# A change to a kernel

A Trainium2 kernel in raw Bass. Each change is traced through the code before it is run; then its result is given, and at the end why.

## The inputs

From the reference program:

~~~python
D_MODEL = 2048
BATCH = 1
SEQ = 256
DEPTH = 1
CHUNK = 64
RET_WIDTH = D_MODEL // 2
RET_HEADS = 8
RET_HEAD_DIM = RET_WIDTH // RET_HEADS
SSM_WIDTH = D_MODEL - RET_WIDTH
SSM_GROUP = 16
SSM_GROUPS = SSM_WIDTH // SSM_GROUP
SSM_STATE = 64
D_FF = -(-8 * D_MODEL // (3 * 256)) * 256
IN_WIDTH = 4 * RET_WIDTH + SSM_WIDTH
ROPE_BASE = 10000.0
EPS = 1e-6
kernel_name = "hybrid_retention_s5_block"
_drawn_inputs = setup_inputs
def setup_inputs(seed: int = 0) -> dict:
    key = jax.random.key(seed)
    ks = jax.random.split(key, 24)
    f32 = jnp.float32
    L = DEPTH
    def nrm(k, shape, scale):
        return jax.random.normal(k, shape, f32) * scale
    def gain(k, shape):
        return 1.0 + 0.02 * jax.random.normal(k, shape, f32)
    n = jnp.arange(SSM_STATE, dtype=f32)
    return {
        "x": nrm(ks[0], (BATCH, SEQ, D_MODEL), 1.0),
        "norm_mix_g": gain(ks[1], (L, D_MODEL)),
        "w_in": nrm(ks[2], (L, D_MODEL, IN_WIDTH), D_MODEL ** -0.5),
        "ret_gn_g": gain(ks[3], (L, RET_WIDTH)),
        "ssm_a_re": -0.5 + 0.01 * nrm(ks[4], (L, SSM_GROUPS, SSM_STATE), 1.0),
        "ssm_a_im": math.pi * n + 0.01 * nrm(ks[5], (L, SSM_GROUPS, SSM_STATE), 1.0),
        "ssm_log_dt": jax.random.uniform(ks[6], (L, SSM_GROUPS), f32, math.log(1e-3), math.log(1e-1)),
        "ssm_b_re": nrm(ks[7], (L, SSM_GROUPS, SSM_STATE, SSM_GROUP), (2 * SSM_GROUP) ** -0.5),
        "ssm_b_im": nrm(ks[8], (L, SSM_GROUPS, SSM_STATE, SSM_GROUP), (2 * SSM_GROUP) ** -0.5),
        "ssm_c_re": nrm(ks[9], (L, SSM_GROUPS, SSM_GROUP, SSM_STATE), (2 * SSM_STATE) ** -0.5),
        "ssm_c_im": nrm(ks[10], (L, SSM_GROUPS, SSM_GROUP, SSM_STATE), (2 * SSM_STATE) ** -0.5),
        "ssm_d": nrm(ks[11], (L, SSM_WIDTH), 1.0),
        "ssm_w_glu": nrm(ks[12], (L, SSM_WIDTH, SSM_WIDTH), SSM_WIDTH ** -0.5),
        "ssm_b_glu": nrm(ks[13], (L, SSM_WIDTH), 0.01),
        "ssm_out_g": gain(ks[14], (L, SSM_WIDTH)),
        "w_out": nrm(ks[15], (L, D_MODEL, D_MODEL), D_MODEL ** -0.5),
        "norm_ffn_g": gain(ks[16], (L, D_MODEL)),
        "w_gate": nrm(ks[17], (L, D_MODEL, D_FF), D_MODEL ** -0.5),
        "w_up": nrm(ks[18], (L, D_MODEL, D_FF), D_MODEL ** -0.5),
        "w_down": nrm(ks[19], (L, D_FF, D_MODEL), D_FF ** -0.5),
        "norm_final_g": gain(ks[20], (D_MODEL,)),
    }
def setup_inputs(seed=0):
    import zlib
    import numpy as np
    out = dict(_drawn_inputs(seed))
    spreads = {}
    factors = {'norm_mix_g': 2.801,
     'ret_gn_g': 54.652,
     'ssm_a_re': 200.0,
     'ssm_b_glu': 45.616,
     'ssm_out_g': 100.96,
     'norm_ffn_g': 18.974,
     'norm_final_g': 23.685,
     'ssm_a_im': 44.008,
     'ssm_log_dt': 45.848,
     'ssm_b_re': 61.48,
     'ssm_b_im': 60.192,
     'ssm_c_re': 60.696,
     'ssm_c_im': 61.384}
    for name, (base, spread) in spreads.items():
        noise = np.random.default_rng([zlib.crc32(name.encode()), seed]).standard_normal(out[name].shape)
        drawn = base * np.exp(spread * noise) if base else spread * noise
        out[name] = __import__('jax').numpy.asarray(drawn.astype(out[name].dtype))
    for name, factor in factors.items():
        out[name] = (out[name] * factor).astype(out[name].dtype)
    return out
~~~

## The kernel

This version passes the check below. Parts that the changes do not touch are left out, as marked.

~~~python
from contextlib import ExitStack
import numpy as np
import concourse.bass as bass
from concourse import mybir
P = 128
D_MODEL = 2048
SEQ = 256
TOK = SEQ // P
CHUNK = 64
HEADS = 8
HEAD_DIM = 128
RET_W = D_MODEL // 2
# ... lines 13 to 16 left out
NCOL = 512
# ... lines 18 to 20 left out
SEEN = SEQ + P
# ... lines 22 to 24 left out
CK = 2 * NCOL
# ... lines 26 to 29 left out
N_OUT = 16
GLU0 = N_IN
RET0 = GLU0 + N_GLU
SSM0 = RET0 + N_OUT
FFN0 = SSM0 + N_OUT
FG = D_FF // NCOL
# ... lines 36 to 42 left out
V_MIX, V_FFN, V_BGLU, V_OUTG, V_RETG, V_SGN, V_TURN, V_COUNT = 0, 16, 32, 40, 48, 56, 58, 59
N_VEC = V_COUNT + 32
VEC_COLS = 128
PAR_COL = VEC_COLS + 2 * SEQ
X_IN = VEC_COLS + 3 * GROUPS + KB * SEQ
# ... lines 48 to 82 left out
Y1T_MM = (69, 72, 74, 76)
Y1T_OUT = (73, 76, 78, 80)
Y1T_AT = (79, 84)
GLU_ORDER = ((0, 0), (1, 0), (0, 1), (1, 1), (2, 0), (2, 1), (3, 0), (3, 1))
GLU_END = (3, 4, 6, 8)
SIDE_FIRST = (GLU0 + 3, GLU0 + 4)
# ... lines 89 to 94 stand in the diff
LAST_SUM = ((1, 0), (1, 0), (1, 1), (1, 1), (1, 2), (1, 3), (1, 2), (1, 3), (0, 0))
LAST_BANK = (6, 0, 7, 1, 2)
OUT_PARTS = ((0, slice(0, 1024)), (0, slice(1024, 2048)),
             (1, slice(768, 1024)), (1, slice(1024, 1536)), (1, slice(1536, 2048)))
ACT_PART = slice(0, 768)
def build(nc, A, out):
# ... lines 101 to 112 left out
    def sem(name):
        return ctx.enter_context(nc.semaphore(name))
    with ctx:
# ... lines 116 to 118 left out
        actA_hi = sb("actA_hi", [P, 8, SEQ], F32R)
        actA_lo = sb("actA_lo", [P, 8, SEQ], F32R)
        m = overlay(
            [("actB_hi", [P, 8, SEQ], F32R), ("actB_lo", [P, 8, SEQ], F32R)],
            [("ffT_hi", [P, 4, SEQ], F32R), ("ffT_lo", [P, 4, SEQ], F32R), ("ff_act", [P, TOK, NCOL], F32)],
        )
        actB_hi, actB_lo, ffT_hi, ffT_lo, ff_act = (m[k] for k in ("actB_hi", "actB_lo", "ffT_hi", "ffT_lo", "ff_act"))
        m = overlay([("x2", [P, TOK, D_MODEL], F32)],
                    [("state", [P, GROUPS, NCH], F32), ("swapped", [P, GROUPS, NCH], F32)],
                    [("below_kT", [P, GROUPS, NCH], F32), ("kT", [P, HEADS, SEQ], F32)],
                    [("warm", [P, NCOL], F32)])
        x2, state, swapped, kT, warm = (m[k] for k in ("x2", "state", "swapped", "kT", "warm"))
        m = overlay([("qT", [P, HEADS, SEQ], F32)], [("ff_turned", [P, 4, TOK, 4, 32], F32), ("ff_moved", [P, TOK, 4, 4, 32], F32)], [("u_tok", [P, TOK, 1024], F32)],
                    [("cosA", [P, HALF, NCH], F32), ("sinA", [P, HALF, NCH], F32)])
        qT, u_tok, cosA, sinA = m["qT"], m["u_tok"], m["cosA"], m["sinA"]
# ... lines 134 to 141 stand in the diff
            [("below_cosB", [P, TOK, RET_W], F32), ("cosB", [P, HALF, NCH], F32), ("sinB", [P, HALF, NCH], F32)],
            [("below_y1", [P, TOK, RET_W], F32), ("y1", [P, 2, LOC, HB, 2, CH], F32)],
            [("x_tok", [P, TOK, D_MODEL], F32)],
            [("g_final", [P, D_MODEL], F32)],
        )
        v, sg, uT, x_tok, g_final = (m[k] for k in ("v", "sg", "uT", "x_tok", "g_final"))
        cos, sin, y1 = (cosA, m["cosB"]), (sinA, m["sinB"]), m["y1"]
        m = overlay(
# ... lines 150 to 155 left out
            [("below_y1B_hi_room", [P, VEC_COLS], F32), ("y1B_hi", [P, 4, SEQ], F32R), ("y1B_lo", [P, 4, SEQ], F32R), ("between", [P, 8, SEQ], F32),
             ("y1A_hi", [P, 4, SEQ], F32R), ("y1A_lo", [P, 4, SEQ], F32R)],
            [("below_h2B_hi_room", [P, VEC_COLS], F32), ("h2B_hi", [P, 8, SEQ], F32R), ("h2B_lo", [P, 8, SEQ], F32R)],
# ... lines 159 to 162 left out
        vec = x_in[:, 0:N_VEC]
# ... lines 164 to 166 left out
        m = overlay(
            [("b_im", [P, GROUPS, CH], F32), ("above_b_im", [P, 2, GROUPS, CH], F32), ("b_re", [P, GROUPS + 1, CH], F32),
             ("c", [P, 2, GROUPS, CH], F32), ("pr", [P, LOC + 1, GROUPS], F32), ("pi", [P, LOC + 1, GROUPS], F32)],
            [("qs", [P, TOK, NCOL], F32), ("qr", [P, TOK, NCOL], F32), ("rot", [P, TOK, NCOL], F32)],
            [("zT", [P, 8, SEQ], F32), ("sqT", [P, 8, SEQ], F32), ("y1T", [P, 8, SEQ], F32)],
# ... lines 172 to 202 left out
        ps = ctx.enter_context(nc.psum_tensor("ps", [P, 8, NCOL], F32))
        R_MIX, R_SSM, R_FFN, R_FIN = range(4)
        u_dram = nc.dram_tensor("u_scratch", (RET_W, SEQ), F32, kind="Internal").ap()
        k_dram = nc.dram_tensor("k_scratch", (NB, 2, P, KPAD * CH), F32, kind="Internal").ap()
        d_raw = [sem(f"d_raw{i}") for i in range(RAW)]
        d_xT = [sem(f"d_xT{i}") for i in range(KB // 2)]
        d_uTst = [sem(f"d_uTst{i}") for i in range(2)]
        d_u = [sem(f"d_u{i}") for i in range(2)]
        d_xtok = [sem(f"d_xtok{i}") for i in range(TOK)]
        d_b, d_c = sem("d_b"), sem("d_c")
        d_swap_back = [sem(f"d_swap_back{i}") for i in range(2)]
        d_dec = [sem(f"d_dec{i}") for i in range(2)]
        d_ktab = [sem(f"d_ktab{i}") for i in range(TBUF)]
        d_kst = [sem(f"d_kst{i}") for i in range(2)]
        d_rope, d_dsk, d_ident, d_xres, d_gfin, d_out = (sem(n) for n in (
            "d_rope", "d_dsk", "d_ident", "d_xres", "d_gfin", "d_out"))
        names = (
            "first_high high_done low_done pe_done xh_ready xl_ready proj_free dve_step pool_step angles_ready turn_step decays_ready scanned state_ready "
            "const_ready warm_ready table_ready c_ready ss_ready rstd_mix_ready rstd_ssm_ready rstd_ffn_ready rstd_fin_ready dt_ready trig_in_ready "
            "trig_ready pow_ready uT_mm u_copied cl_ready wb_ready wb0_ready wb_mm k_mm wbT_ready "
            "kpsum_free kst_ready r8_ready b_pad_ready v_mm v_free qr_ready qk_mm qk_free score_mm sT_ready head_mm out_free "
            "bn_ready rret_ready ret_ready retT_mm ret_hi ret_lo y_mm y1_ready zero_ready vt_ready vT_mm y1T_mm y1T_ready y1T_hi_ready y1T_lo_ready sig_ready "
            "zT_ready sqT_ready ssm_hi ssm_lo sq_added ssq_mm ssq_ready cols_added last_added h2_mm h2_hi h2_lo x2_sq silu_ready ff_ready "
# ... lines 226 to 231 stand in the diff
            first = VEC_COLS + SEQ * kb + (3 * GROUPS if kb >= 2 else 0)
            return slice(first, first + SEQ)
        def in_col(n):
            return IN_COLS[n // GRP]
        def chunk_source(n):
            if n < GLU0:
                c, k = in_col(n), 2 * (n % GRP)
                w = A["w_in"]
            elif n < RET0:
                pair, half_ = GLU_ORDER[n - GLU0]
                return A["ssm_w_glu"][4 * P * half_:4 * P * (half_ + 1), SEQ * pair:SEQ * (pair + 1)
                                      ].rearrange("(b p) n -> p b n", p=P)
            elif n < SSM0:
                c, k = (n - RET0) // 4, 2 * ((n - RET0) % 4)
                w = A["w_out"]
            elif n < FFN0:
                c, k = (n - SSM0) // 4, 8 + 2 * ((n - SSM0) % 4)
# ... lines 249 to 252 left out
            return w[k * P:(k + 2) * P, c * NCOL:(c + 1) * NCOL].rearrange("(b p) n -> p b n", p=P)
        def h2(kb, part):
            if kb < 8:
                return (actA_hi, actA_lo)[part][:, kb, :]
            return (h2B_hi, h2B_lo)[part][:, kb - 8, :]
        def act_block(kb, part):
            if kb < 8:
                return (actA_hi, actA_lo)[part][:, kb, :]
            return (actB_hi, actB_lo)[part][:, kb - 8, :]
# ... lines 262 to 264 left out
            return slice(BG * b, BG * (b + 1))
        raw2 = raw[:].rearrange("p s (b n) -> p s b n", b=2)
        raw4 = raw[:].rearrange("p s (b n) -> p s b n", b=4)
        kst_w = kst[:].rearrange("p u h (d c) -> p u h d c", c=CH)
        def state_half(h):
            at = slice(HALF * h, HALF * (h + 1))
# ... lines 271 to 276 stand in the diff
        def flat(x):
            return x.rearrange("p g k -> p (g k)")
        @block.sync
        def _(sp):
            def load(n, src, turn=None):
                slot = n % RAW
                if turn is not None:
                    sp.wait_ge(S["low_done"], turn * TURN + (n - RAW + 1))
                elif n >= RAW:
# ... lines 286 to 295 stand in the diff
                else:
                    sp.wait_ge(S["sT_ready"], h - 1)
                sp.dma_start(dec[:, h % 2], A["decay"][h]).then_inc(d_dec[h % 2], 16)
            def before(n):
                if n < KB // 2:
                    at = slice((0, PAR_COL)[n] if n < 2 else x_cols(2 * n).start, x_cols(2 * n + 1).stop)
                    sp.dma_start(x_in[:, at], A["x_in"][:, at]).then_inc(d_xT[n], 16)
                for t in range(TOK):
                    if n == 8 + 2 * t:
                        sp.dma_start(x_tok[:, t], A["x_tok"][:, t]).then_inc(d_xtok[t], 16)
                if n == 9:
                    sp.dma_start(ident[:], A["ident"]).then_inc(d_ident, 16)
                if n == 11:
                    sp.dma_start(b_re[:, 0:GROUPS], A["bc"][:, 0]).then_inc(d_b, 16)
                    sp.dma_start(b_im[:], A["bc"][:, 1]).then_inc(d_b, 16)
                if n == 17:
                    sp.dma_start(c_tab[:], A["bc"][:, 2:4]).then_inc(d_c, 16)
                if n == 19:
                    sp.dma_start(dsk[:], A["dsk"]).then_inc(d_dsk, 16)
                    sp.dma_start(eye16[:], A["eye16"]).then_inc(d_dsk, 16)
                if n == LAST_V_AT + 6:
                    sp.wait_ge(S["vT_mm"], NB)
                    sp.dma_start(rope[:], A["rope"]).then_inc(d_rope, 16)
                for h in range(HEADS):
                    if n == DECAY_LOAD[h]:
                        load_decay(h)
                if n == GLU0 + 9:
                    sp.wait_ge(S["y1T_mm"], 4)
                    sp.wait_ge(S["score_mm"], HEADS)
                    sp.dma_start(x2[:], A["x_tok"]).then_inc(d_xres, 16)
            for n in range(LOOP0):
# ... lines 327 to 332 stand in the diff
                for c in range(TURN):
                    if c < 2 * GRP:
                        w = A["w_gate"] if c < GRP else A["w_up"]
                        k = 2 * (c % GRP)
                        src = w[k * P:(k + 2) * P, bass.ds((j + 1) * NCOL, NCOL)]
                    else:
                        col, k = divmod(c - 2 * GRP, 2)
                        src = A["w_down"][bass.ds(j * (4 * P) + 2 * k * P, 2 * P), col * NCOL:(col + 1) * NCOL]
# ... lines 341 to 348 stand in the diff
                load(TAIL0 + c, A["w_down"][row:row + 2 * P, col * NCOL:(col + 1) * NCOL]
                     .rearrange("(b p) n -> p b n", p=P))
            for i, (t, at) in enumerate(OUT_PARTS):
                sp.wait_ge(S["fin_ready"], i + 1)
                sp.dma_start(out[:, t, at], x_gain[:, t, at]).then_inc(d_out, 16)
            sp.wait_ge(d_out, 16 * (len(OUT_PARTS) + 1))
        @block.scalar
        def _(act):
            def high(n, turn=None, at=None):
# ... lines 358 to 366 left out
                if turn is None and n == 0:
                    nc.scalar.activation(w_hi[:, 0, 0:NCOL], raw[:, 0, 0:NCOL], ACT.Copy).then_inc(S["first_high"], 1)
                    nc.scalar.activation(w_hi[:, 0, NCOL:], raw[:, 0, NCOL:], ACT.Copy).then_inc(S["high_done"], 1)
                    return
                nc.scalar.activation(w_hi[:, s % SPL], raw[:, s % RAW], ACT.Copy).then_inc(S["high_done"], 1)
            def xh(r):
                act.wait_ge(d_xT[r], 16)
                for kb in (2 * r, 2 * r + 1):
                    nc.scalar.activation(act_block(kb, 0), x_in[:, x_cols(kb)], ACT.Copy, scale=vec[:, V_MIX + kb:V_MIX + kb + 1]
# ... lines 376 to 378 left out
            nc.scalar.activation(half[:, 0:1], warm[:, 0:1], ACT.Copy).then_inc(S["table_ready"], 1)
            def ret_out(p):
                act.wait_ge(S["head_mm"], 2 * p + 2)
                nc.scalar.activation(ret[:, 2 * p:2 * p + 2].rearrange("p h s -> p (h s)"), ps[:, 7],
                                     ACT.Copy).then_inc(S["out_free"], 1)
            def turn_table(h, step):
                c, s = flat(cos[h][:]), flat(sin[h][:])
                if step == 0:
                    act.wait_ge(S["angles_ready"], h + 1)
                    ins = nc.scalar.activation(s, c, ACT.Sin, scale=vec[:, V_TURN:V_TURN + 1])
                else:
                    act.wait_ge(S["turn_step"], 4 * h + step)
                    if step == 1:
                        ins = nc.scalar.activation(c, c, ACT.Sin, scale=3.1415925)
                    elif step == 2:
                        ins = nc.scalar.activation(c, c, ACT.Square, scale=float(np.sqrt(2.0)))
                    else:
                        act.wait_ge(S["const_ready"], 1)
                        ins = nc.scalar.activation(c, c, ACT.Identity, bias=ones[:], scale=-1.0)
                ins.then_inc(S["turn_step"], 1)
            def qk_evac(i):
# ... lines 400 to 403 left out
                nc.scalar.activation(dst.rearrange("p (a b) s -> p a (b s)", a=2), ps[:, 4:6], ACT.Copy
                                     ).then_inc(S["qk_free"], 1)
            def side(n):
                gi, r = divmod(n - 4 - (GRP - 1), GRP)
# ... lines 408 to 414 left out
                if n == 24:
                    act.wait_ge(d_c, 16)
                    for x, scale in ((0, vec[:, V_SGN + 1:V_SGN + 2]), (1, -1.0)):
                        c_flat = c_tab[:, x].rearrange("p g c -> p (g c)")
                        nc.scalar.activation(c_flat, c_flat, ACT.Copy, scale=scale).then_inc(S["c_ready"], 1)
                if n == 8:
                    act.wait_ge(S["trig_in_ready"], 1)
                    nc.scalar.activation(scr[:, 6], scr[:, 4], ACT.Sin).then_inc(S["trig_ready"], 1)
                    nc.scalar.activation(scr[:, 7], scr[:, 4], ACT.Sin, scale=0.5).then_inc(S["trig_ready"], 1)
# ... lines 424 to 426 left out
                if 0 <= evac < len(IN_COLS):
# ... lines 428 to 432 left out
                    for t in range(TOK):
                        src = ps[:, 2 * (gi % 2) + t]
                        scale = rstd[:, R_MIX, t:t + 1]
                        half_ = (c % 2) * NCOL
                        if c >= 8:
                            dst, func = u_tok[:, t, half_:half_ + NCOL], ACT.Copy
                        elif c >= 6:
                            dst, func = sg[:, t, half_:half_ + NCOL], ACT.Silu
                        elif c >= 4:
                            dst, func = v[:, t, half_:half_ + NCOL], ACT.Copy
                        else:
                            dst, func = qs[:, t], ACT.Copy
# ... lines 445 to 450 left out
                        nc.scalar.activation(dst, src, func, scale=scale).then_inc(S["proj_free"], 1)
                for h in range(2):
                    if n == U_TR[h] + 4:
                        act.wait_ge(S["uT_mm"], h + 1)
                        nc.scalar.activation(uT[:, 4 * h:4 * h + 4].rearrange("p (a b) s -> p a (b s)", a=2),
                                             ps[:, 4:6], ACT.Copy).then_inc(S["u_copied"], 1)
                for b in range(NB):
                    if n == WB_AT[b]:
# ... lines 459 to 462 left out
                        nc.scalar.activation(wb[b % 3][:, :, 0], b_re[:, s5_group(b)], ACT.Copy
                                             ).then_inc(S["wb0_ready"], 1)
                    if n == TR_AT[b] + 4:
# ... lines 466 to 468 left out
                        nc.scalar.activation(wbT[:, b % 2].rearrange("p (a g) s -> p a (g s)", a=2), ps[:, 4:6],
                                             ACT.Copy).then_inc(S["wbT_ready"], 1)
                    if n == (V_AT + (LAST_V_AT,))[b + 1] + 4:
# ... lines 472 to 474 left out
                        for x, to in enumerate((state, swapped)):
                            nc.scalar.activation(to[:, s5_group(b), 1:],
                                                 ps[:, 6, 2 * P * x:2 * P * (x + 1)].rearrange("p (g k) -> p g k", g=BG)
                                                 [:, :, 0:NCH - 1], ACT.Copy).then_inc(S["v_free"], 1)
                    if n == V_AT[b] + 4:
# ... lines 480 to 483 left out
                        nc.scalar.activation(vt[:, :, 0:P], sums, ACT.Copy).then_inc(S["vt_ready"], 1)
                        nc.scalar.activation(vt[:, :, P:], sums[:, :, 0:STATE], ACT.Copy).then_inc(S["vt_ready"], 1)
                    if n == K_AT[b] + 4:
# ... lines 487 to 491 left out
                        nc.scalar.activation(kst_w[:, b % 2, :, LOC - 1:], ps[:, K_BANK[b], 0:2 * P]
                                             .rearrange("p (h d c) -> p h d c", h=2, c=CH), ACT.Copy
# ... lines 494 to 501 left out
                for h in range(2):
                    if 0 <= n - TURN_AT[h] < 4:
                        turn_table(h, n - TURN_AT[h])
                    if n == DECAYS_AT[h]:
# ... lines 506 to 510 left out
                        nc.scalar.activation(decays[:, :, 1:], scr[:, 0, HALF * h:HALF * (h + 1)].unsqueeze(2)
                                             .to_broadcast([P, HALF, NCH - 1]), ACT.Copy
# ... lines 513 to 520 left out
                for h in range(2):
                    if n == Y1T_AT[h]:
                        act.wait_ge(S["y1T_ready"], 4 * h + 4)
                        act.wait_ge(S["y_mm"], NB)
                        nc.scalar.activation(y1T_parts[h][0][:], y1T[:, 4 * h:4 * h + 4], ACT.Copy
                                             ).then_inc(S["y1T_hi_ready"], 1)
                    if n == RET_TR[h] + 4:
                        ret_high(h)
                for p in range(4):
                    if n == GLU0 + GLU_END[p] + 3:
                        glu_pair(p)
                    if p % 2 and n == GLU0 + GLU_END[p] + 4:
# ... lines 533 to 540 stand in the diff
                if r == 0:
                    act.wait_ge(S["cl_ready"], NB)
                src = ps[:, (7, 6)[h]].rearrange("p (j q a k) -> p a j q k", j=4, q=4, a=TOK)
                dst = y1T[:, 4 * h:4 * h + 4].rearrange("p q (a j k) -> p a j q k", a=TOK, j=LOC)
                for a in range(TOK):
                    nc.scalar.activation(dst[:, a, 4 * part:4 * part + 4], src[:, a], ACT.Copy
                                         ).then_inc(S["y1T_ready"], 1)
            def glu_pair(p):
                act.wait_ge(S["pe_done"], GLU0 + GLU_END[p])
                for j in range(2):
                    c8 = 2 * p + j
                    nc.scalar.activation(zT[:, c8], ps[:, 2 * (p % 2) + j, 0:SEQ], ACT.Sigmoid,
                                         bias=vec[:, V_BGLU + c8:V_BGLU + c8 + 1]).then_inc(S["sig_ready"], 1)
            def glu_half(q):
# ... lines 555 to 557 left out
                for c in range(4):
                    c8 = 4 * q + c
                    nc.scalar.activation(actB_hi[:, c8], zT[:, c8], ACT.Copy,
                                         scale=vec[:, V_OUTG + c8:V_OUTG + c8 + 1]).then_inc(S["ssm_hi"], 1)
            def ret_high(q):
                for p in (2 * q, 2 * q + 1):
                    act.wait_ge(S["retT_mm"], p + 1)
                    for h in range(2):
                        nc.scalar.activation(actA_hi[:, 2 * p + h], ps[:, 4 + p, SEQ * h:SEQ * (h + 1)], ACT.Copy,
# ... lines 567 to 577 stand in the diff
                for t in range(TOK):
                    if c or t:
                        act.wait_ge(S["x2_sq"], 2 * c + t)
                    nc.scalar.activation(sqT[:, 0:2].rearrange("p a s -> p (a s)"),
                                         x2[:, t, NCOL * c:NCOL * (c + 1)], ACT.Square,
                                         accum_out=ss4[:, 0, c, t:t + 1]).then_inc(S["x2_sq"], 1)
# ... lines 584 to 589 left out
                else:
                    high(n)
                    side(n)
            def silu(chunks):
                act.wait_ge(S["pe_done"], chunks)
                for t in range(TOK):
                    nc.scalar.activation(ff_act[:, t], ps[:, t], ACT.Silu, scale=rstd[:, R_FFN, t:t + 1]
                                         ).then_inc(S["silu_ready"], 1)
            def ffT_high(count):
                act.wait_ge(d_moved, count * MOVED)
                nc.scalar.activation(turned_view(ffT_hi[:]), moved_view, ACT.Copy
                                     ).then_inc(S["ffT_hi_ready"], 1)
            act.wait_ge(S["rstd_ffn_ready"], 1)
            silu(FFN0 + GRP)
            for n in range(FFN0 + GRP + 4, LOOP0 + SPL):
                high(n)
            def turn(j, last=False):
# ... lines 607 to 613 stand in the diff
                    if last and c == 2 * GRP + 8:
                        act.wait_ge(S["ffT_mm"], 1)
                        nc.scalar.activation(ffE_hi[:].rearrange("p (a b) s -> p a (b s)", a=2), ps[:, 0:2], ACT.Copy
                                             ).then_inc(S["ffT_hi_ready"], 1)
            with act.Fori(0, FG - 2) as j:
                turn(j)
# ... lines 620 to 622 left out
            for i, (t, at) in enumerate(LAST_ORDER):
# ... lines 624 to 627 left out
                nc.scalar.activation(y1T[:, 0:2].rearrange("p a s -> p (a s)")[:, 0:at.stop - at.start],
                                     x2[:, t, at], ACT.Square, scale=D_MODEL ** -0.5,
# ... lines 630 to 633 left out
            nc.scalar.activation(x_gain[:, 1, at], x_gain[:, 1, at], ACT.Copy, scale=rstd[:, R_FIN, 1:2]
# ... lines 635 to 638 left out
        def _(dve):
# ... lines 640 to 655 left out
            def xl(r):
                dve.wait_ge(S["xh_ready"], 2 * r + 2)
                for kb in (2 * r, 2 * r + 1):
                    last = gain_low(act_block(kb, 1), x_in[:, x_cols(kb)], V_MIX + kb, act_block(kb, 0))
                last.then_inc(S["xl_ready"], 1)
            def gain_low(dst, src, at, hi):
                return stt(dst, src, vec[:, at:at + 1], hi.bitcast(F32), ALU.mult, ALU.subtract)
# ... lines 663 to 691 left out
            def s5_params():
# ... lines 693 to 710 left out
                sgn = vec[:, V_SGN:V_SGN + 1]
# ... lines 712 to 716 left out
            def s5_powers(done):
# ... lines 718 to 729 left out
                link(ts(pi[:].rearrange("p d g -> p (d g)"), pi[:].rearrange("p d g -> p (d g)"),
                        vec[:, V_SGN:V_SGN + 1], None, ALU.mult))
# ... lines 732 to 759 left out
            def angle_table(h):
# ... lines 761 to 765 left out
                link(tt(c[:], scr[:, 2, HALF * h:HALF * (h + 1)].unsqueeze(2).to_broadcast([P, HALF, NCH]),
                        vec[:, V_COUNT:V_COUNT + NCH].unsqueeze(1).to_broadcast([P, HALF, NCH]), ALU.mult))
# ... lines 768 to 855 left out
            def glu_half(q):
# ... lines 857 to 861 left out
                for c in range(4 * q, 4 * q + 4):
                    gain_low(actB_lo[:, c], zT[:, c], V_OUTG + c, actB_hi[:, c]).then_inc(S["ssm_lo"], 1)
            def ret_low(q):
                for p in (2 * q, 2 * q + 1):
                    dve.wait_ge(S["ret_hi"], 2 * p + 2)
                    for h in range(2):
                        gain_low(actA_lo[:, 2 * p + h], ps[:, 4 + p, SEQ * h:SEQ * (h + 1)], V_RETG + 2 * p + h,
                                 actA_hi[:, 2 * p + h]).then_inc(S["ret_lo"], 1)
            def h2_low(c):
                for k in range(4):
# ... lines 872 to 879 stand in the diff
                dve.wait_ge(S["pe_done"], RET0 + 4 * (c + 1))
                cols = x2[:, :, NCOL * c:NCOL * (c + 1)]
                b0 = 2 * (c % 2)
                tt(cols, ps[:, b0:b0 + 2], cols, ALU.add).then_inc(S["cols_added"], 1)
            def out_col_ssm(c):
                if c == 0:
                    dve.wait_ge(S["rstd_ssm_ready"], 1)
                dve.wait_ge(S["pe_done"], SSM0 + 4 * (c + 1))
                dve.wait_ge(S["cols_added"], c + 1)
                for t in range(TOK):
                    cols = x2[:, t, NCOL * c:NCOL * (c + 1)]
                    last = stt(cols, ps[:, 2 * (c % 2) + t], rstd[:, R_SSM, t:t + 1], cols, ALU.mult, ALU.add)
                last.then_inc(S["cols_added"], 1)
            def ff(count, chunks):
                dve.wait_ge(S["pe_done"], chunks)
                dve.wait_ge(S["silu_ready"], count * 2)
                for t in range(TOK):
                    last = stt(ff_act[:, t], ps[:, 2 + t], rstd[:, R_FFN, t:t + 1], ff_act[:, t], ALU.mult, ALU.mult)
                last.then_inc(S["ff_ready"], 1)
            def turn_blocks(count, moved):
# ... lines 900 to 906 stand in the diff
                                               x[:, t].rearrange("p (k b j) -> p k b j", k=4, b=4))
                last.then_inc(S["turned"], 1)
            def ffT_low(count):
                dve.wait_ge(S["ffT_hi_ready"], count)
                tt(turned_view(ffT_lo[:]), moved_view,
                   turned_view(ffT_hi[:]).bitcast(F32), ALU.subtract).then_inc(S["ffT_lo_ready"], 1)
            def down_col(chunks, before, c):
                dve.wait_ge(S["pe_done"], chunks)
                dve.wait_ge(S["cols_added"], before)
                b0 = 6 - 2 * (c % 2)
                cols = x2[:, :, NCOL * c:NCOL * (c + 1)]
                tt(cols, ps[:, b0:b0 + 2], cols, ALU.add).then_inc(S["cols_added"], 1)
            def side(n):
# ... lines 920 to 970 left out
                        tt(sqT[:, 0:k], sqT[:, 0:k], sqT[:, k:2 * k], ALU.add).then_inc(S["sq_added"], 1)
                if n == RET0 + SQUARES_AT + 5:
                    dve.wait_ge(S["ssq_mm"], 1)
                    ts(ss[:, R_SSM], ps[:, 4, 0:TOK], 1 / RET_W, EPS, ALU.mult, ALU.add).then_inc(S["ssq_ready"], 1)
                c, r = divmod(n - (RET0 + 7), 4)
                if r == 0 and 0 <= c < 4:
# ... lines 977 to 985 stand in the diff
            for n in range(LOOP0 + SPL):
                if n < KB // 2:
                    xl(n)
                if n in SIDE_FIRST_LOW:
                    side(n)
                    low(n)
                else:
                    low(n)
                    side(n)
            def turn(j, last=False):
                for c in range(SPL, TURN + SPL):
                    low(None, turn=j, at=LOOP0 + c)
                    if c == GRP + SPL + 4:
                        ffT_low(j + 1)
                    if c == 2 * GRP + 3:
                        ff(j + 2, j * TURN + (LOOP0 + 2 * GRP))
                    if not last and c == 2 * GRP + 4:
                        turn_blocks(j + 2, (j + 1) * MOVED)
                    if last and c == 2 * GRP + 8:
                        dve.wait_ge(S["ffT_hi_ready"], FG)
                        tt(ffE_lo[:].rearrange("p (a b) s -> p a (b s)", a=2), ps[:, 0:2],
                           ffE_hi[:].rearrange("p (a b) s -> p a (b s)", a=2).bitcast(F32), ALU.subtract
                           ).then_inc(S["ffT_lo_ready"], 1)
                    if c >= 2 * GRP + 5 and c % 2:
                        col = (c - 2 * GRP - 5) // 2
                        down_col(j * TURN + (LOOP0 + 2 * GRP + 2 * col + 2), j * 4 + (col + 5), col)
# ... lines 1012 to 1014 left out
            def add_col(col):
                at = slice(NCOL * col, NCOL * (col + 1))
                dve.wait_ge(S["pe_done"], TAIL0 + 2 * col + 2)
                dve.wait_ge(S["cols_added"], 4 * (FG - 1) + col + 5)
                for t in range(TOK):
                    tt(x2[:, t, at], ps[:, 6 - 2 * (col % 2) + t], x2[:, t, at], ALU.add
                       ).then_inc(S["last_added"], 1)
            def gain_col(col):
                at = slice(NCOL * col, NCOL * (col + 1))
                dve.wait_ge(S["last_added"], 2 * col + 2)
                tt(x_gain[:, :, at], x2[:, :, at], g_final[:, at].unsqueeze(1).to_broadcast([P, TOK, NCOL]),
                   ALU.mult).then_inc(S["gain_done"], 1)
            def add_part(i):
                t, at = LAST_ORDER[i]
                dve.wait_ge(S["last_mm"], i - 3)
                if i == 4:
                    dve.wait_ge(S["cols_added"], 4 * FG + 4)
                tt(x2[:, t, at], ps[:, LAST_BANK[i - 4], 0:at.stop - at.start], x2[:, t, at], ALU.add
                   ).then_inc(S["last_added"], 1)
            def gain_part(i):
                t, at = LAST_ORDER[i]
                dve.wait_ge(S["last_added"], i + 1)
                tt(x_gain[:, t, at], x2[:, t, at], g_final[:, at], ALU.mult).then_inc(S["gain_done"], 1)
# ... lines 1038 to 1068 left out
        def _(pool):
# ... lines 1070 to 1075 left out
            def rsqrt(dst, src, ready, width=TOK):
                tt(dst, src, half[:, 0:width], ALU.pow).then_inc(ready, 1)
# ... lines 1078 to 1145 left out
            pool.wait_ge(S["ssq_ready"], 1)
# ... lines 1147 to 1169 left out
        def _(pe):
# ... lines 1171 to 1175 left out
            def column_chunk(n, s, blocks, banks, first, last):
                parts = [(k, t, slice(NCOL * k, NCOL * (k + 1)), slice(P * t, P * (t + 1))) for k in range(2) for t in range(TOK)]
# ... lines 1178 to 1183 left out
            def chunk_by_kinds(n, blocks, banks, first, last):
                s = n % SPL
                parts = [(k, t, slice(NCOL * k, NCOL * (k + 1)), slice(P * t, P * (t + 1))) for k in range(2) for t in range(TOK)]
# ... lines 1187 to 1206 left out
            def act_pair(kb):
                return [(act_block(kb + k, 0), act_block(kb + k, 1)) for k in range(2)]
            def h2_pair(kb):
                return [(h2(kb + k, 0), h2(kb + k, 1)) for k in range(2)]
            def ff_pair(hi, lo, kb):
                return [(hi[:, kb + k], lo[:, kb + k]) for k in range(2)]
            def u_transposes(h):
# ... lines 1214 to 1219 left out
                for blk in range(4 * h, 4 * h + 4):
                    for t in range(TOK):
                        at = (blk % 2) * SEQ
                        o = ps[:, 4 + blk // 2 % 2, at:at + SEQ].rearrange("p (j a k) -> p a j k", j=LOC, a=TOK)[:, t]
# ... lines 1224 to 1235 left out
            def k_tables(b):
# ... lines 1237 to 1244 left out
                for g in range(BG):
                    h, q = divmod(g, 4)
# ... lines 1247 to 1271 left out
            def qk_transposes(i):
# ... lines 1273 to 1279 left out
                for h in range(4):
                    for t in range(TOK):
                        at = (h % 2) * SEQ + t * P
                        ins = tr(ps[:, 4 + h // 2, at:at + P], qr[:, t, P * h:P * (h + 1)], ident[:])
                ins.then_inc(S["qk_mm"], 1)
            def score(h):
# ... lines 1286 to 1289 left out
                for a in range(TOK):
                    ins = mm(ps[:, 4 + h % 2, SEQ * a:SEQ + P * a], kT[:, h, P * a:P * (a + 1)], qT[:, h, P * a:],
                             start=True, stop=True)
                ins.then_inc(S["score_mm"], 1)
            def head(h):
# ... lines 1295 to 1298 left out
                elif h % 2 == 0:
# ... lines 1300 to 1302 left out
                for t in range(TOK):
                    at = (h % 2) * SEQ + t * P
# ... lines 1305 to 1329 left out
            def y1_transposes(r):
                h, part = divmod(r, 2)
# ... lines 1332 to 1340 left out
            def ret_transposes(q):
# ... lines 1342 to 1347 left out
                for p in (2 * q, 2 * q + 1):
                    for h in range(2):
                        for t in range(TOK):
                            at = SEQ * h + P * t
                            ins = tr(ps[:, 4 + p, at:at + P], ret[:, 2 * p + h, P * t:P * (t + 1)], ident[:])
                    ins.then_inc(S["retT_mm"], 1)
            def channel_squares():
                pe.wait_ge(S["const_ready"], 1)
                pe.wait_ge(S["sq_added"], 2)
                pe.wait_ge(S["ret_lo"], 4)
                for t in range(TOK):
                    for k in range(2):
                        ins = mm(ps[:, 4, t:t + 1], sqT[:, k, P * t:P * (t + 1)], ones[:], start=(k == 0), stop=(k == 1))
# ... lines 1361 to 1370 stand in the diff
                        col = P * (4 * c + k)
                        ins = tr(ps[:, 4 + 2 * (c % 2) + k // 2, at:at + P], x2[:, t, col:col + P], ident[:])
                ins.then_inc(S["h2_mm"], 1)
            def ff_transposes(count, bank=4):
                pe.wait_ge(S["ff_ready"], count)
                for k in range(4):
                    for t in range(TOK):
                        at = (k % 2) * SEQ + t * P
                        ins = tr(ps[:, bank + k // 2, at:at + P], ff_act[:, t, P * k:P * (k + 1)], ident[:])
                ins.then_inc(S["ffT_mm"], 1)
            def side(n):
# ... lines 1382 to 1404 left out
                    if n == SCORE_AT[h]:
                        score(h)
                for r in range(4):
                    if n == Y1T_MM[r]:
                        y1_transposes(r)
                for q in range(2):
# ... lines 1411 to 1417 stand in the diff
                mm(ps[:, 7, 0:width], warm[:, 0:P], warm[:, 0:width], start=True, stop=True)
            for n in range(N_IN):
                gi, i = divmod(n, GRP)
                if i == 0 and gi >= 2:
                    pe.wait_ge(S["proj_free"], 2 * gi - 2)
                chunk_by_kinds(n, act_pair(2 * i), 2 * (gi % 2), i == 0, i == GRP - 1)
                side(n)
            for n in range(GLU0, RET0):
# ... lines 1426 to 1433 left out
                for k in range(4):
                    hi, lo = (x[:, k] for x in y1T_parts[half_])
                    for j in range(2):
                        at = slice(SEQ * k + P * j, SEQ * k + P * (j + 1))
                        o = ps[:, 2 * (pair % 2) + j, 0:SEQ]
# ... lines 1439 to 1444 left out
            for n in range(RET0, FFN0):
                idx, i = divmod(n - RET0, 4)
                c, part = idx % 4, idx // 4
                if i == 0 and idx >= 2:
                    pe.wait_ge(S["cols_added"], idx - 1)
                if part == 0 and i == 0 and c < 2:
                    pe.wait_ge(S["sig_ready"], 6 + 2 * c)
                if part == 0 and c == 0:
                    pe.wait_ge(S["ret_lo"], 2 * i + 2)
# ... lines 1454 to 1458 left out
            for n in range(FFN0, LOOP0):
                up, i = divmod(n - FFN0, GRP)
                if n == FFN0:
                    pe.wait_ge(S["cols_added"], 7)
                if n == FFN0 + GRP:
                    pe.wait_ge(S["cols_added"], 8)
                if not up and i % 2 == 0:
                    pe.wait_ge(S["h2_lo"], 2 * i + 4)
# ... lines 1467 to 1469 left out
            def turn(j, final=False):
                for c in range(TURN):
                    part, i = divmod(c, GRP)
# ... lines 1473 to 1481 left out
                    else:
                        col, k = divmod(i, 2)
                        if k == 0 and col >= 2:
                            pe.wait_ge(S["cols_added"], j * 4 + (7 + col))
# ... lines 1486 to 1488 left out
                    if c == GRP - 1:
                        pe.wait_ge(S["cols_added"], j * 4 + 8)
# ... lines 1491 to 1493 left out
            for i in range(GRP // 2):
                col, k = divmod(i, 2)
                if k == 0:
                    pe.wait_ge(S["cols_added"], 4 * (FG - 1) + 7 + col)
# ... lines 1498 to 1500 left out
                column_chunk(None, i % SPL, ff_pair(ffE_hi, ffE_lo, 2 * k), 6 - 2 * (col % 2), k == 0, k == 1)
            for i, (t, cols) in enumerate(LAST_ORDER[4:]):
                tok = slice(P * t, P * (t + 1))
                col, start = divmod(cols.start, NCOL)
# ... lines 1505 to 1507 left out
                for k in range(4):
# ... lines 1509 to 1511 left out
                    at = slice(NCOL * (k % 2) + start, NCOL * (k % 2) + start + width)
                    ins = three(ps[:, LAST_BANK[i], 0:width], ffE_hi[:, k, tok], ffE_lo[:, k, tok],
# ... lines 1514 to 1538 left out
def kernel(**inputs):
# ... lines 1540 to 1554 left out
    xT = x.T.reshape(KB, P, SEQ).transpose(1, 0, 2)
    vec = np.concatenate([cols("norm_mix_g"), cols("norm_ffn_g"), cols("ssm_b_glu"), cols("ssm_out_g"),
# ... lines 1557 to 1560 left out
    arrays = {
        "x_in": np.concatenate([vec, np.zeros((P, VEC_COLS - N_VEC), np.float32), xT[:, :2].reshape(P, -1), par,
# ... lines 1563 to 1574 left out
    A = {n: nc.dram_tensor("in_" + n, x.shape, mybir.dt.from_np(x.dtype), kind="ExternalInput").ap()
# ... lines 1576 to 1579 left out
    y = r.results[0]["out"].transpose(1, 0, 2).reshape(SEQ, D_MODEL)[np.argsort(_time_order())]
    return np.ascontiguousarray(y).reshape(1, SEQ, D_MODEL)
~~~

## The check

Each version is built for the chip and then run in the instruction-level simulator with its race detector on. The run must end, and the outputs must be finite and agree with the reference within bounds. A version can fail by a data race, a semaphore race, a deadlock, NaN or inf, wrong values, a read of memory that it has not written, or a refusal by the build. The simulator fills memory that was never written with NaN and refuses most reads of bytes that still belong to an earlier tile.

## Change 1, to the kernel above

~~~diff
--- before.py
+++ after.py
@@ -89,6 +89,7 @@
 SIDE_FIRST_LOW = (GLU0 + 4,)
 SQUARES_AT = 8
 MOVED = 16 * 16
+COLS_MOVED = 3
 PAIRS = [(a, b) for a in range(4) for b in range(4)]
 LAST_ORDER = tuple((t, slice(NCOL * c, NCOL * (c + 1))) for c, t in ((0, 0), (0, 1), (1, 0), (1, 1), (2, 0), (3, 0), (2, 1))
                    ) + ((1, slice(1536, 1792)), (1, slice(1792, 2048)))
@@ -134,8 +135,10 @@
         ret = qT
         ff_turned, ff_moved = m["ff_turned"], m["ff_moved"]
         m = overlay([("u_loc", [P, GROUPS, NCH], F32)],
-                    [("ffE_hi", [P, 4, SEQ], F32R), ("ffE_lo", [P, 4, SEQ], F32R)])
+                    [("ffE_hi", [P, 4, SEQ], F32R), ("ffE_lo", [P, 4, SEQ], F32R)],
+                    [("x2_turned", [P, 4, TOK, 4, 32], F32), ("x2_moved", [P, TOK, 4, 4, 32], F32)])
         u_loc, ffE_hi, ffE_lo = (m[k] for k in ("u_loc", "ffE_hi", "ffE_lo"))
+        col_turned, col_moved = (ff_turned, m["x2_turned"]), (ff_moved, m["x2_moved"])
         m = overlay(
             [("v", [P, TOK, RET_W], F32), ("sg", [P, TOK, RET_W], F32)],
             [("below_uT", [P, TOK, RET_W], F32), ("uT", [P, 8, SEQ], F32)],
@@ -226,6 +229,7 @@
             "turned ffT_mm ffT_hi_ready ffT_lo_ready fin_sq gain_done fin_ready fin1_ready last_mm"
         ).split()
         d_moved = sem("d_moved")
+        d_cols = [sem(f"d_cols{i}") for i in range(COLS_MOVED)]
         S = {n: sem(n) for n in names}
         block = ctx.enter_context(nc.Block())
         def x_cols(kb):
@@ -271,6 +275,12 @@
             return state[:, at], swapped[:, at]
         def y_half(b):
             return slice(2 * P * (b % 2), 2 * P * (b % 2 + 1))
+        def turned_col(c, k):
+            if c < COLS_MOVED:
+                return col_moved[c % 2][:].rearrange("p t a k j -> p (t a) k j")[:, :, k]
+            return ps[:, 4 + 2 * (c % 2) + k // 2, SEQ * (k % 2):SEQ * (k % 2 + 1)]
+        def col_block(x, c):
+            return x.rearrange("p (b j) -> p b j", j=32) if c < COLS_MOVED else x
         moved_view = ff_moved[:].rearrange("p t a k j -> p (t a) k j")
         def turned_view(x):
             return x.rearrange("p k (c j) -> p c k j", j=32)
@@ -286,10 +296,10 @@
                     sp.wait_ge(S["low_done"], n - RAW + 1)
                 glu = turn is None and GLU0 <= n < RET0
                 sp.dma_start((raw4 if glu else raw2)[:, slot], src).then_inc(d_raw[slot], 16)
-            def move(pairs, turned, moved):
+            def move(pairs, turned, moved, landed):
                 for a, b in pairs:
                     sp.dma_start(moved[32 * b:32 * b + 32, :, a].rearrange("p t k j -> p t (k j)"),
-                                 turned[32 * a:32 * a + 32, b].rearrange("p t k j -> p t (k j)")).then_inc(d_moved, 16)
+                                 turned[32 * a:32 * a + 32, b].rearrange("p t k j -> p t (k j)")).then_inc(landed, 16)
             def load_decay(h):
                 if h < 2:
                     sp.wait_ge(S["y_mm"], 3)
@@ -327,6 +337,13 @@
                 before(n)
                 if n:
                     load(n, chunk_source(n))
+                c, r = divmod(n - (SSM0 + 11), 4)
+                if 0 <= c < COLS_MOVED and r < 2:
+                    if r == 0:
+                        sp.wait_ge(S["turned"], c + 1)
+                        if c == 2:
+                            sp.wait_ge(S["h2_lo"], 4)
+                    move(PAIRS[8 * r:8 * r + 8], col_turned[c % 2], col_moved[c % 2], d_cols[c])
             sp.wait_ge(S["ret_ready"], 2)
             sp.dma_start(g_final[:], A["g_final"]).then_inc(d_gfin, 16)
             with sp.Fori(0, FG - 1) as j:
@@ -341,8 +358,8 @@
                     load(LOOP0 + c, src.rearrange("(b p) n -> p b n", p=P), turn=j)
                     if 5 <= c < 13:
                         if c == 5:
-                            sp.wait_ge(S["turned"], j + 1)
-                        move(PAIRS[2 * (c - 5):2 * (c - 4)], ff_turned, ff_moved)
+                            sp.wait_ge(S["turned"], j + (COLS_MOVED + 1))
+                        move(PAIRS[2 * (c - 5):2 * (c - 4)], ff_turned, ff_moved, d_moved)
             for c in range(GRP):
                 col, k = divmod(c, 2)
                 row = (FG - 1) * 4 * P + 2 * k * P
@@ -533,8 +550,12 @@
                         glu_half(p // 2)
                 c, r = divmod(n - (SSM0 + 9), 4)
                 if r == 0 and 0 <= c < 4:
+                    if c == 3:
+                        h2_high(c)
+                    x2_square(c)
+                c, r = divmod(n - (SSM0 + 12), 4)
+                if r == 0 and 0 <= c < COLS_MOVED:
                     h2_high(c)
-                    x2_square(c)
             def y1T_out(r):
                 h, part = divmod(r, 2)
                 act.wait_ge(S["y1T_mm"], r + 1)
@@ -567,11 +588,13 @@
                                              scale=vec[:, V_RETG + 2 * p + h:V_RETG + 2 * p + h + 1]
                                              ).then_inc(S["ret_hi"], 1)
             def h2_high(c):
-                act.wait_ge(S["h2_mm"], c + 1)
+                if c < COLS_MOVED:
+                    act.wait_ge(d_cols[c], MOVED)
+                else:
+                    act.wait_ge(S["h2_mm"], 1)
                 for k in range(4):
                     kb = 4 * c + k
-                    src = ps[:, 4 + 2 * (c % 2) + k // 2, SEQ * (k % 2):SEQ * (k % 2 + 1)]
-                    nc.scalar.activation(h2(kb, 0), src, ACT.Copy, scale=vec[:, V_FFN + kb:V_FFN + kb + 1]
+                    nc.scalar.activation(col_block(h2(kb, 0), c), turned_col(c, k), ACT.Copy, scale=vec[:, V_FFN + kb:V_FFN + kb + 1]
                                          ).then_inc(S["h2_hi"], 1)
             def x2_square(c):
                 act.wait_ge(S["cols_added"], 5 + c)
@@ -607,7 +630,7 @@
                 for c in range(SPL, TURN + SPL):
                     high(None, turn=j, at=LOOP0 + c)
                     if c == GRP + SPL - 1:
-                        act.wait_ge(S["turned"], j + 1)
+                        act.wait_ge(S["turned"], j + (COLS_MOVED + 1))
                         silu(j * TURN + (LOOP0 + GRP))
                     if c == GRP + SPL + 3:
                         ffT_high(j + 1)
@@ -872,8 +895,8 @@
                     kb = 4 * c + k
                     if k % 2 == 0:
                         dve.wait_ge(S["h2_hi"], kb + 2)
-                    src = ps[:, 4 + 2 * (c % 2) + k // 2, SEQ * (k % 2):SEQ * (k % 2 + 1)]
-                    gain_low(h2(kb, 1), src, V_FFN + kb, h2(kb, 0)).then_inc(S["h2_lo"], 1)
+                    gain_low(col_block(h2(kb, 1), c), turned_col(c, k), V_FFN + kb, col_block(h2(kb, 0), c)
+                             ).then_inc(S["h2_lo"], 1)
             def out_col_ret(c):
                 if c == 0:
                     dve.wait_ge(d_xres, 16)
@@ -900,7 +923,16 @@
                 dve.wait_ge(S["ff_ready"], count)
                 if moved is not None:
                     dve.wait_ge(d_moved, moved)
+                else:
+                    dve.wait_ge(d_cols[2], MOVED)
                 turned_blocks(ff_turned, ff_act)
+            def turn_column(c):
+                dve.wait_ge(S["cols_added"], 5 + c)
+                if c == 0:
+                    dve.wait_ge(S["ret_lo"], 8)
+                if c >= 2:
+                    dve.wait_ge(d_cols[c - 2], MOVED)
+                turned_blocks(col_turned[c % 2], x2[:, :, NCOL * c:NCOL * (c + 1)])
             def turned_blocks(to, x):
                 for t in range(TOK):
                     last = nc.vector.transpose(to[:, :, t].rearrange("p b k j -> p k b j"),
@@ -977,9 +1009,13 @@
                     out_col_ret(c)
                 if r == 0 and 4 <= c < 8:
                     out_col_ssm(c - 4)
-                c, r = divmod(n - (SSM0 + 9), 4)
-                if r == 0 and 0 <= c < 4:
+                    if c - 4 < COLS_MOVED:
+                        turn_column(c - 4)
+                c, r = divmod(n - (SSM0 + 13), 4)
+                if r == 0 and 0 <= c < COLS_MOVED:
                     h2_low(c)
+                if n == SSM0 + 21:
+                    h2_low(3)
                 if n == LOOP0 + 3:
                     ff(1, LOOP0)
                     turn_blocks(1, None)
@@ -1361,10 +1397,7 @@
                 ins.then_inc(S["ssq_mm"], 1)
             def h2_transposes(c):
                 pe.wait_ge(S["cols_added"], 5 + c)
-                if c >= 2:
-                    pe.wait_ge(S["h2_lo"], 4 * (c - 1))
-                elif c == 0:
-                    pe.wait_ge(S["ssq_ready"], 1)
+                pe.wait_ge(S["ssq_ready"], 1)
                 for k in range(4):
                     for t in range(TOK):
                         at = (k % 2) * SEQ + t * P
@@ -1411,7 +1444,7 @@
                     if n == RET_TR[q]:
                         ret_transposes(q)
                 c, r = divmod(n - (SSM0 + 5), 4)
-                if r == 0 and 0 <= c < 4:
+                if r == 0 and c == 3:
                     h2_transposes(c)
             pe.wait_ge(S["warm_ready"], 1)
             for width in (NCOL, NCOL, NCOL // 2):
~~~

### Trace

1. Hunks in order.
   - `COLS_MOVED = 3` is new.
   - `x2_turned` and `x2_moved` overlay `u_loc` and `ffE_hi/lo`. `col_turned` and `col_moved` pair them with `ff_turned` and `ff_moved`, which lie on `qT` (also `ret`).
   - Three semaphores `d_cols` are added, with helpers `turned_col` and `col_block`.
   - `move` takes its semaphore as an argument. SP moves columns 0-2 at n = SSM0+11+4c and the chunk after it. The `turned` waits in the loop rise by 3.
   - ACT: `x2_square(c)` stays at SSM0+9+4c, `h2_high(0..2)` goes to SSM0+12+4c, and `h2_high(3)` stays at SSM0+21. The waits become `d_cols` or `h2_mm` 1, and the silu guard becomes j+4.
   - DVE: `turn_column` follows `out_col_ssm`. `h2_low(0..2)` runs at SSM0+13+4c, and `h2_low(3)` at SSM0+21. `turn_blocks(1, None)` waits `d_cols[2]`.
   - PE: only `h2_transposes(3)` remains, with `ssq_ready`.

2. Space and shapes. `x2_turned` is 4·2·4·32·4 = 4096 bytes per partition and so is `x2_moved`. `ffE_hi` and `ffE_lo` are 4·256·4 = 4096 each, so the overlay does not grow. Three more semaphores join 88 names plus a few dozen DMA ones, below the 256 on the core, of which some are reserved.

3. Does the moved layout give the transpose? The transpose writes `turned[32a+r, b, t, k, s] = x[32a+s, t, 128k+32b+r]`. The DMA writes `moved[32b+r, t, a, k, s]` from it, so the partition is the feature inside block k and (t, a, s) is the token. `turned_col` gives [P, 8, 32] in (t a), j order, and `col_block` splits 256 into 8×32 in the same order. Values agree. ACT and DVE read SBUF here, all operands start at partition 0, and offsets are whole fp32 elements, so they are legal. For c = 3 both helpers return the old PSUM view and the flat [P, 256].

4. Counts of `turned`. Columns give 1, 2, 3 and `turn_blocks(1)` gives 4. In the loop SP waits j+4, so j = 0 waits 4, matching ff block 1. `turn_blocks(j+2)` for j = 0..FG-3 ends at FG+2. The last turn, j = FG-2, waits FG+2 on ACT. All are reachable and each names the right producer.

5. Counts of `d_cols`. Each column has two calls of 8 pairs, 16 DMAs of 16, total 256 = `MOVED`. Only the full total is awaited, which is what the Trainium skill asks of DMA counts, and each column has its own semaphore. `d_moved` counts only ff moves, so `(j+1) * MOVED` still holds.

6. Buffer reuse.
   - Could column 2 overwrite column 0 in `ff_turned`? `turn_column(2)` waits `d_cols[0]`.
   - In `ff_moved`? SP waits `h2_lo` 4 before column 2, and each `h2_low` waited `h2_hi`, so ACT and DVE are both finished with it.
   - Could ff block 1 overwrite column 2 in `ff_turned`? `turn_blocks(1, None)` waits `d_cols[2]`.
   - In `ff_moved`? SP waits `turned` 4, produced at LOOP0+3 on DVE, after `h2_low(2)` at SSM0+21 on that strict-FIFO queue.

7. First writes over older tenants.
   - `ff_turned` lies on `ret`, which `ret_transposes` reads. `turn_column(0)` waits `ret_lo` 8, which follows `ret_hi` 8 and `retT_mm` 4, so those reads are over.
   - `x2_turned` lies on `u_loc`. `turn_column(1)` waits `cols_added` 6, behind `pe_done` SSM0+8; matmuls complete in program order, so PE reads for `y_mm` are finished.
   - Later `ffE_hi` is written by ACT, which waited `d_cols[1]`. `ffE_lo` is written by DVE, which waited the `h2_hi` counts of column 1.

8. Removed PE transposes carried waits: does `x2_square(0)` now write `sqT[:, 0:2]` while `channel_squares` reads it? It no longer follows `h2_high(0)`, which depended on `ssq_ready`. But it waits `cols_added` 5, and `out_col_ssm(0)` first waits `rstd_ssm_ready`, which Pool produces after `pool.wait_ge(S["ssq_ready"], 1)`, itself after `ssq_mm`. The read is ordered first.

9. `h2_high(0)` overwrites `actA_hi`. The chain is `d_cols[0]`, `turned` 1, `cols_added` 5, `pe_done` SSM0+4, beyond the RET chunks that use `actA`. DVE reads of `actA_hi` in `ret_low` are covered by `ret_lo` 8. Column 2 goes to `h2B`, later than before.

10. PSUM. Only banks 6 and 7 (column 3) are written by `h2_transposes`. Earlier `ret_low` reads of banks 6-7 end at `ret_lo` 8, awaited by PE at RET0+3. Bank 4's ssq read is covered by the `ssq_ready` wait. Before the down columns reuse 6 and 7, PE has waited `h2_lo` 2·6+4 = 16.

11. Deadlock trial.
    - SP at SSM0+11, having issued that load, waits `turned` 1. DVE reaches it at SSM0+7 with loads already issued and `pe_done` SSM0+4.
    - ACT at SSM0+12 waits moves that SP issues at SSM0+11 and 12. DVE at SSM0+13 waits that ACT.
    - SP at SSM0+19 waits `turned` 3 (DVE SSM0+15) and `h2_lo` 4 (DVE SSM0+13).
    - PE stops after chunk SSM0+17 for `cols_added` 8, produced at DVE SSM0+19. PE stops before chunk SSM0+20 for `h2_lo` 12, produced at SSM0+21 after `low(SSM0+21)`. Side code at LOOP0+3 inside `range(LOOP0 + SPL)` implies SPL ≥ 4, so splits two or three chunks ahead have slots.
    - `h2_high(3)` needs `h2_mm` 1, from the transposes at SSM0+17.
    No cycle.

12. Order of `h2_hi` and `h2_lo`. ACT runs columns at 12, 16, 20, 21 and DVE at 13, 17, 21, 21, column 2 before 3 (`h2_low(2)` precedes the `n == SSM0 + 21` line). Counts therefore still name blocks in order for PE waits 4, 8, 12, 16.

13. Weighing. No printed place fails. Lines left out might hold another wait on `h2_mm` or `turned`, but nothing printed points to one. The riskiest new access is the column 2 DMA into `ff_moved`, closed by `sp.wait_ge(S["h2_lo"], 4)`; the scratch write in `x2_square(0)` is next, closed through `rstd_ssm_ready`. The forecast is a pass.

Verdict before the run: it passes the check (chance of passing: 86 in 100).

### Result

The version passed the check.

## Why change 1 passed

A near version failed with a semaphore race:

~~~text
SemaphoreRace: Activation (I-1292) waits for semaphore $134 d_moved >= 256, which can be met by SP (I-327) (incremented it to 144), SP (I-328) (incremented it to 160), SP (I-329) (incremented it to 176), SP (I-330) (incremented it to 192), SP (I-331) (incremented it to 208), SP (I-332) (incremented it to 224), SP (I-333) (incremented it to 240), SP (I-334) (incremented it to 256) and also by SP (I-328) (incremented it to 160), SP (I-329) (incremented it to 176), SP (I-330) (incremented it to 192), SP (I-331) (incremented it to 208), SP (I-332) (incremented it to 224), SP (I-333) (incremented it to 240), SP (I-334) (incremented it to 256), SP (I-342) (incremented it to 272): on hardware the w [cut]
~~~

From that version to this one (the hunks that bear on the fault; 5 others are left out):

~~~diff
--- before.py
+++ after.py
@@ -230,4 +230,5 @@
         ).split()
         d_moved = sem("d_moved")
+        d_cols = [sem(f"d_cols{i}") for i in range(COLS_MOVED)]
         S = {n: sem(n) for n in names}
         block = ctx.enter_context(nc.Block())
@@ -296,8 +297,8 @@
                 glu = turn is None and GLU0 <= n < RET0
                 sp.dma_start((raw4 if glu else raw2)[:, slot], src).then_inc(d_raw[slot], 16)
-            def move(pairs, turned, moved):
+            def move(pairs, turned, moved, landed):
                 for a, b in pairs:
                     sp.dma_start(moved[32 * b:32 * b + 32, :, a].rearrange("p t k j -> p t (k j)"),
-                                 turned[32 * a:32 * a + 32, b].rearrange("p t k j -> p t (k j)")).then_inc(d_moved, 16)
+                                 turned[32 * a:32 * a + 32, b].rearrange("p t k j -> p t (k j)")).then_inc(landed, 16)
             def load_decay(h):
                 if h < 2:
@@ -343,5 +344,5 @@
                         if c == 2:
                             sp.wait_ge(S["h2_lo"], 4)
-                    move(PAIRS[8 * r:8 * r + 8], col_turned[c % 2], col_moved[c % 2])
+                    move(PAIRS[8 * r:8 * r + 8], col_turned[c % 2], col_moved[c % 2], d_cols[c])
             sp.wait_ge(S["ret_ready"], 2)
             sp.dma_start(g_final[:], A["g_final"]).then_inc(d_gfin, 16)
@@ -359,5 +360,5 @@
                         if c == 5:
                             sp.wait_ge(S["turned"], j + (COLS_MOVED + 1))
-                        move(PAIRS[2 * (c - 5):2 * (c - 4)], ff_turned, ff_moved)
+                        move(PAIRS[2 * (c - 5):2 * (c - 4)], ff_turned, ff_moved, d_moved)
             for c in range(GRP):
                 col, k = divmod(c, 2)
@@ -589,5 +590,5 @@
             def h2_high(c):
                 if c < COLS_MOVED:
-                    act.wait_ge(d_moved, (c + 1) * MOVED)
+                    act.wait_ge(d_cols[c], MOVED)
                 else:
                     act.wait_ge(S["h2_mm"], 1)
~~~

The weakest place is the signal that a column's moves have landed. SP may issue column 1 while column 0 is still in flight: besides the slot wait on `low_done` in `load`, its only gate there is `sp.wait_ge(S["turned"], c + 1)`, and `turn_column(1)` waits for no move. In this version each column increments its own `d_cols[c]`, 16 DMAs of 16 = 256 = `MOVED`, and `act.wait_ge(d_cols[c], MOVED)` can be met only when all 16 have finished.

In the near version every move incremented `d_moved`, and ACT waited `(c + 1) * MOVED`. The message shows the wait for 256 met either with I-327 to I-334, or without I-327 and with I-342, which reaches 272. I-342 is likely column 1's first move and the wait likely `h2_high(0)`'s. One of column 0's pieces could then be missing when ACT reads.

The message, which is cut, shows the rule at work: with DMAs in flight on one semaphore, an increment that a wait did not count must be ordered after the wait or after the increments that the wait counted. The Trainium skill's DMA page agrees and reports stale data on trn2 when in-flight DMAs share a semaphore.

The loop may keep one `d_moved`: SP waits `turned` at `j + (COLS_MOVED + 1)`, and for j ≥ 1 the `turn_blocks` behind that count first waited for the previous block's full total.

The trace in hindsight. The forecast was right. Step 5 decided it: full totals only, and "each column has its own semaphore". It did not show that columns 0 and 1 can be in flight together, nor why the loop's single `d_moved` is safe. Step 13 named the column 2 overwrite as the riskiest access and did not mention the landing count, on which the near version tripped.

Recounted: 88 names, 4096 bytes, `turned` ending at FG+2, `h2_lo` 16.

Step 7 rests on left-out lines for who reads `u_loc`, step 8 for Pool's code between `ssq_ready` and `rstd_ssm_ready`, and step 11 for the slot waits behind its SPL inference. The pass settles these for the checker only; a chip was not run.

To carry over. When a change adds DMA batches whose totals are awaited, check whether a later batch can be issued before the earlier one has landed; if so, a wait for a running total on one semaphore that the later batch's increments can fill is unsafe, and a semaphore per batch in flight cures it, as does holding the later batch until the earlier one has landed, as the loop does.
